# A change to a kernel

A Trainium2 kernel in Tile for eight cores. Each change is traced through the code before it is run; then its result is given, and at the end why.

## The reference

~~~python
import jax, jax.numpy as jnp
from jax import lax
import numpy as np
D_MODEL = 1024
BATCH = 1
SEQ = 1024
DEPTH = 2
N_A = DEPTH // 2
N_B = DEPTH - N_A
N_META = 16
A_EXPAND = 128
A_HEADS = D_MODEL // A_EXPAND
A_DV = D_MODEL // A_HEADS
A_CHUNK = 64
B_HEADS = 16
B_HDIM = D_MODEL // B_HEADS
Q_BLOCK = 128
FG_BIAS_INIT = 2.0
D_FF = ((8 * D_MODEL // 3 + 63) // 64) * 64
CONV_W = 3
EPS = 1e-6
kernel_name = "yoco_hgrn2_fox_hybrid"
def rmsnorm(x, g):
    xf = x.astype(jnp.float32)
    y = xf * lax.rsqrt(jnp.mean(xf * xf, axis=-1, keepdims=True) + EPS)
    return (y * g.astype(jnp.float32)).astype(x.dtype)
def causal_dwconv(u, w):
    C = u.shape[-1]
    return lax.conv_general_dilated(
        u, w[:, None, :].astype(u.dtype), window_strides=(1,),
        padding=[(CONV_W - 1, 0)], dimension_numbers=("NWC", "WIO", "NWC"),
        feature_group_count=C)
def conv_ffn(x, w_up, conv_w, w_down):
    u = causal_dwconv(x @ w_up, conv_w)
    gate, val = jnp.split(u, 2, axis=-1)
    return (jax.nn.silu(gate) * val) @ w_down
def gla_chunks(q, k, v, logf, s0):
    b = jnp.cumsum(logf, axis=3)
    b_last = b[..., -1:, :]
    q_in = q * jnp.exp(b)
    k_in = k * jnp.exp(-b)
    k_out = k * jnp.exp(b_last - b)
    C = q.shape[3]
    causal = jnp.tril(jnp.ones((C, C), dtype=bool))
    attn = jnp.where(causal, jnp.einsum("bhnck,bhnsk->bhncs", q_in, k_in), 0.0)
    o_intra = jnp.einsum("bhncs,bhnsv->bhncv", attn, v)
    dS = jnp.einsum("bhnck,bhncv->bhnkv", k_out, v)
    decay = jnp.exp(b_last[..., 0, :])
    def step(S, inp):
        d, ds = inp
        return d[..., :, None] * S + ds, S
    S_fin, S_in = lax.scan(step, s0, (jnp.moveaxis(decay, 2, 0), jnp.moveaxis(dS, 2, 0)))
    S_in = jnp.moveaxis(S_in, 0, 2)
    o_inter = jnp.einsum("bhnck,bhnkv->bhncv", q_in, S_in)
    return o_intra + o_inter, S_fin
def hgrn2_mixer(x, w_in, lb, head_gain, w_out):
    Bsz, T, _ = x.shape
    q, f_pre, i, g = jnp.split(x @ w_in, 4, axis=-1)
    f = lb + (1.0 - lb) * jax.nn.sigmoid(f_pre.astype(jnp.float32))
    logf = jnp.log(f)
    k = 1.0 - f
    def heads(t):
        return t.astype(jnp.float32).reshape(Bsz, T, A_HEADS, -1).transpose(0, 2, 1, 3)
    qh, kh, vh, lh = heads(q), heads(k), heads(i), heads(logf)
    def meta_part(t):
        return t[:, :, :N_META][:, :, None]
    def real_part(t):
        return t[:, :, N_META:].reshape(Bsz, A_HEADS, -1, A_CHUNK, t.shape[-1])
    s0 = jnp.zeros((Bsz, A_HEADS, A_EXPAND, A_DV), jnp.float32)
    o_meta, s_meta = gla_chunks(meta_part(qh), meta_part(kh), meta_part(vh), meta_part(lh), s0)
    o_real, _ = gla_chunks(real_part(qh), real_part(kh), real_part(vh), real_part(lh), s_meta)
    o = jnp.concatenate([o_meta.reshape(Bsz, A_HEADS, N_META, A_DV),
                         o_real.reshape(Bsz, A_HEADS, T - N_META, A_DV)], axis=2)
    o = o.transpose(0, 2, 1, 3)
    o = o * lax.rsqrt(jnp.mean(o * o, axis=-1, keepdims=True) + EPS)
    o = o * head_gain.astype(jnp.float32).reshape(A_HEADS, A_DV)
    o = o.reshape(Bsz, T, D_MODEL).astype(x.dtype) * jax.nn.silu(g)
    return o @ w_out
def shared_kv(h, kv_norm, kv_w, fg_b):
    Bsz, T, _ = h.shape
    proj = rmsnorm(h, kv_norm) @ kv_w
    k = proj[..., :D_MODEL].reshape(Bsz, T, B_HEADS, B_HDIM).transpose(0, 2, 1, 3)
    v = proj[..., D_MODEL:2 * D_MODEL].reshape(Bsz, T, B_HEADS, B_HDIM).transpose(0, 2, 1, 3)
    zf = proj[..., 2 * D_MODEL:].astype(jnp.float32) + fg_b.astype(jnp.float32)
    c = jnp.cumsum(jax.nn.log_sigmoid(zf), axis=1).transpose(0, 2, 1)
    return k, v, c
def fox_mixer(x, w_q, w_out, k, v, c):
    Bsz, T, _ = x.shape
    q = (x @ w_q).reshape(Bsz, T, B_HEADS, B_HDIM).transpose(0, 2, 1, 3)
    scale = 1.0 / np.sqrt(B_HDIM).astype(np.float32)
    bounds = [(0, N_META)] + [(N_META + n * Q_BLOCK, N_META + (n + 1) * Q_BLOCK)
                              for n in range((T - N_META) // Q_BLOCK)]
    outs = []
    for s, e in bounds:
        logits = jnp.einsum("bhqd,bhkd->bhqk", q[:, :, s:e], k[:, :, :e]).astype(jnp.float32) * scale
        logits = logits + (c[:, :, s:e, None] - c[:, :, None, :e])
        mask = jnp.arange(s, e)[:, None] >= jnp.arange(e)[None, :]
        p = jax.nn.softmax(jnp.where(mask, logits, -1e30), axis=-1)
        outs.append(jnp.einsum("bhqk,bhkd->bhqd", p.astype(v.dtype), v[:, :, :e]))
    o = jnp.concatenate(outs, axis=2).transpose(0, 2, 1, 3).reshape(Bsz, T, D_MODEL)
    return o @ w_out
def setup_float32(seed: int = 0) -> dict:
    key = jax.random.key(0)
    ks = jax.random.split(key, 16)
    D = D_MODEL
    def nrm(k, shape, scale):
        return jax.random.normal(k, shape, jnp.float32) * scale
    return {
        "x": nrm(ks[0], (BATCH, SEQ, D), 1.0),
        "meta_tokens": nrm(ks[1], (N_META, D), 1.0),
        "norm_gains": 1.0 + nrm(ks[2], (DEPTH, 4, D), 0.05),
        "a_w_in": nrm(ks[3], (N_A, D, 4 * D), D ** -0.5),
        "a_lb_logits": nrm(ks[4], (N_A + 1, D), 0.1),
        "a_head_norm": 1.0 + nrm(ks[5], (N_A, D), 0.05),
        "a_w_out": nrm(ks[6], (N_A, D, D), D ** -0.5),
        "kv_norm": 1.0 + nrm(ks[7], (D,), 0.05),
        "kv_w": nrm(ks[8], (D, 2 * D + B_HEADS), D ** -0.5),
        "fg_b": FG_BIAS_INIT + nrm(ks[9], (B_HEADS,), 0.1),
        "b_w_q": nrm(ks[10], (N_B, D, D), D ** -0.5),
        "b_w_out": nrm(ks[11], (N_B, D, D), D ** -0.5),
        "ffn_w_up": nrm(ks[12], (DEPTH, D, 2 * D_FF), D ** -0.5),
        "ffn_conv": nrm(ks[13], (DEPTH, CONV_W, 2 * D_FF), CONV_W ** -0.5),
        "ffn_w_down": nrm(ks[14], (DEPTH, D_FF, D), D_FF ** -0.5),
    }
def reference_float32(x, meta_tokens, norm_gains, a_w_in, a_lb_logits, a_head_norm, a_w_out,
              kv_norm, kv_w, fg_b, b_w_q, b_w_out, ffn_w_up, ffn_conv, ffn_w_down):
    Bsz = x.shape[0]
    meta = jnp.broadcast_to(meta_tokens[None].astype(x.dtype), (Bsz, N_META, D_MODEL))
    h = jnp.concatenate([meta, x], axis=1)
    lb_all = jnp.cumsum(jax.nn.softmax(a_lb_logits.astype(jnp.float32), axis=0), axis=0)
    k_sh = v_sh = c_sh = None
    for l in range(DEPTH):
        g = norm_gains[l]
        hn = rmsnorm(h, g[0])
        if l < N_A:
            mix = hgrn2_mixer(hn, a_w_in[l], lb_all[l], a_head_norm[l], a_w_out[l])
        else:
            if l == N_A:
                k_sh, v_sh, c_sh = shared_kv(h, kv_norm, kv_w, fg_b)
            j = l - N_A
            mix = fox_mixer(hn, b_w_q[j], b_w_out[j], k_sh, v_sh, c_sh)
        h = h + rmsnorm(mix, g[1])
        ff = conv_ffn(rmsnorm(h, g[2]), ffn_w_up[l], ffn_conv[l], ffn_w_down[l])
        h = h + rmsnorm(ff, g[3])
    return h[:, N_META:]
_drawn_inputs = setup_float32
def setup_float32(seed=0):
    import zlib
    import numpy as np
    out = dict(_drawn_inputs(seed))
    spreads = {}
    factors = {}
    for name, (base, spread) in spreads.items():
        noise = np.random.default_rng([zlib.crc32(name.encode()), seed]).standard_normal(out[name].shape)
        drawn = base * np.exp(spread * noise) if base else spread * noise
        out[name] = __import__('jax').numpy.asarray(drawn.astype(out[name].dtype))
    for name, factor in factors.items():
        out[name] = (out[name] * factor).astype(out[name].dtype)
    return out
def setup_inputs():
    return {k: jnp.asarray(v).astype(jnp.bfloat16) for k, v in setup_float32(0).items()}
def reference(**inputs):
    out = reference_float32(**{k: v.astype(jnp.float32) for k, v in inputs.items()})
    return jax.tree.map(lambda v: v.astype(jnp.bfloat16), out)
~~~

## The kernel

This version passes the check below. Parts that the changes do not touch are left out, as marked.

~~~python
from concourse import mybir
import concourse.bass as bass
AF = mybir.ActivationFunctionType
OP = mybir.AluOpType
BF = mybir.dt.bfloat16
F32 = mybir.dt.float32
GROUPS = [list(range(8))]
EPS = 1e-6
NEG = -1e30
MT = (128, 128, 88)
NTOK = (66, 64)
OFF = (2, 0)
def input_shard_spec():
    c8 = ("core_a", "core_b", "hbm")
    return {
        "meta_tokens": (c8, None),
        "a_lb_logits": (None, c8),
        "a_head_norm": (None, c8),
        "fg_b": (c8,),
        "b_w_q": (None, None, c8),
    }
def kernel(tc, ins, outs):
    nc = tc.nc
    V, S, P, T, SY = nc.vector, nc.scalar, nc.gpsimd, nc.tensor, nc.sync
    out = outs[0]
    pid = nc.sync.partition_id()
    import contextlib
    es = contextlib.ExitStack()
    with es:
        cst = es.enter_context(tc.sbuf_pool(name="cst", bufs=1))
        wts = es.enter_context(tc.sbuf_pool(name="wts", bufs=1))
        act = es.enter_context(tc.sbuf_pool(name="act", bufs=1))
        wk = es.enter_context(tc.sbuf_pool(name="wk", bufs=2))
# ... lines 34 to 36 left out
        def big():
            return pbig.tile([128, 1024], F32, name="big", tag="big")
        def mixp():
            return pmix.tile([128, 1024], F32, name="mix", tag="mix")
        def sm():
            return psm.tile([128, 512], F32, name="sm", tag="sm")
        def smb():
            return psm.tile([128, 1024], BF, name="smb", tag="sm")
        def wf(n=528, bufs=6):
            return wk.tile([128, n], F32, name="wf", tag="wf%d" % n, bufs=bufs)
        def wb(n=528, bufs=8):
            return wk.tile([128, n], BF, name="wb", tag="wb%d" % n, bufs=bufs)
        xr = []
        for w in range(2):
            t = wk.tile([128, 1024], BF, name="xr%d" % w, tag="scr", bufs=2)
            if w == 0:
                SY.dma_start(out=t[0:2, :], in_=ins["meta_tokens"][:, :])
            SY.dma_start(out=t[OFF[w]:NTOK[w], :], in_=ins["x"][0, bass.ds(pid * 64 + 512 * w, 64), :])
            xr.append(t)
        rows = cst.tile([128, 128], BF, name="rows")
        V.memset(rows[:], 0.0)
        SY.dma_start(out=rows[0:64, :], in_=ins["norm_gains"][:, :, :].rearrange("l i (k c) -> (l i k) c", c=128))
        SY.dma_start(out=rows[64:72, :], in_=ins["kv_norm"][:].rearrange("(k c) -> k c", c=128))
        SY.dma_start(out=rows[72:74, :], in_=ins["a_lb_logits"][:, :])
        SY.dma_start(out=rows[74:75, :], in_=ins["a_head_norm"][:, :])
        for half in range(2):
            for j in range(3):
                r0 = 75 + half * 18 + j * 6
                SY.dma_start(
                    out=rows[r0:r0 + 6, 0:MT[j]],
                    in_=ins["ffn_conv"][:, :, bass.ds(pid * 344 + (2752 * half + 128 * j), MT[j])].rearrange("l c n -> (l c) n"),
                )
        fgb = cst.tile([128, 2], BF, name="fgb")
        SY.dma_start(out=fgb[:], in_=ins["fg_b"][:].partition_broadcast(128))
        def load_cols(dst, src2d, c0, n):
            SY.dma_start(out=dst, in_=src2d[:, bass.ds(c0, n)].rearrange("(k p) n -> p k n", p=128))
        w_in = wts.tile([128, 8, 512], BF, name="w_in", tag="w_qkv")
        for j in (1, 3, 0, 2):
            load_cols(w_in[:, :, j * 128:(j + 1) * 128], ins["a_w_in"][0], pid * 128 + 1024 * j, 128)
        def load_wo(name, src):
            t = wts.tile([128, 8, 1024], BF, name=name, tag="w_o")
            for q in range(4):
                SY.dma_start(out=t[:, 2 * q:2 * q + 2, :], in_=src[256 * q:256 * q + 256, :].rearrange("(k p) n -> p k n", p=128))
            return t
        def load_up(l):
            t = wts.tile([128, 8, 688], BF, name="w_up%d" % l, tag="w_up")
            for half in range(2):
                load_cols(t[:, :, 344 * half:344 * half + 344], ins["ffn_w_up"][l], pid * 344 + 2752 * half, 344)
            return t
        def load_down(l):
            t = wts.tile([128, 8, 3, 1024], BF, name="w_dn%d" % l, tag="w_dn")
            src = ins["ffn_w_down"][l].rearrange("(s q) n -> q s n", q=344)
            for j in range(3):
                for hh in range(4):
                    SY.dma_start(out=t[0:MT[j], 2 * hh:2 * hh + 2, j, :], in_=src[128 * j:128 * j + MT[j], 2 * hh:2 * hh + 2, :])
            return t
        onesB = cst.tile([128, 128], BF, name="onesB")
        V.memset(onesB[:], 1.0)
        onesF = cst.tile([128, 128], F32, name="onesF")
        V.memset(onesF[:], 1.0)
        identF = cst.tile([128, 128], F32, name="identF")
        P.affine_select(out=identF[:], in_=onesF[:], pattern=[[-1, 128]], compare_op=OP.is_equal, fill=0.0, base=0, channel_multiplier=1)
        identB = cst.tile([128, 128], BF, name="identB")
        V.tensor_copy(out=identB[:], in_=identF[:])
        nhalf = cst.tile([128, 1], F32, name="nhalf")
        V.memset(nhalf[:], -0.5)
        epsc = cst.tile([128, 1], F32, name="epsc")
        V.memset(epsc[:], EPS)
        onec = cst.tile([128, 1], F32, name="onec")
        V.memset(onec[:], 1.0)
        maskA = cst.tile([128, 4, 128], BF, name="maskA")
        V.memset(maskA[:], 1.0)
        P.affine_select(out=maskA[:], in_=maskA[:], pattern=[[0, 4], [1, 128]], compare_op=OP.is_ge, fill=0.0, base=0, channel_multiplier=-1)
        V.memset(maskA[0:64, :, 64:128], 0.0)
        mscan = cst.tile([128, 528], F32, name="mscan")
        V.memset(mscan[:], 1.0)
        V.memset(mscan[:, 0:512].rearrange("p (c t) -> p c t", t=64)[:, :, 0:1], 0.0)
        V.memset(mscan[:, 512:513], 0.0)
        triU = cst.tile([128, 128], F32, name="triU")
        P.affine_select(out=triU[:], in_=onesF[:], pattern=[[1, 128]], compare_op=OP.is_ge, fill=0.0, base=0, channel_multiplier=-1)
        IS = cst.tile([128, 2, 128], BF, name="IS")
        mS = cst.tile([128, 2, 128], BF, name="mS")
        mT = cst.tile([128, 2, 128], BF, name="mT")
        V.memset(mS[:], 0.0)
        V.memset(mT[:], 0.0)
        for h in range(2):
            for e in range(2):
                sl = slice(64 * h, 64 * h + 64)
                V.tensor_copy(out=IS[sl, e, :], in_=identF[64 * e:64 * e + 64, :])
                P.affine_select(out=mS[sl, e, :], in_=mS[sl, e, :], pattern=[[-1, 128]], compare_op=OP.is_ge, fill=NEG, base=64 * e, channel_multiplier=1)
                P.affine_select(out=mT[sl, e, :], in_=mT[sl, e, :], pattern=[[1, 128]], compare_op=OP.is_ge, fill=NEG, base=-64 * e, channel_multiplier=-1)
        ps = smb()
        T.transpose(ps[:, 0:128], rows[:], identB[:])
        cols = cst.tile([128, 128], F32, name="cols")
        V.tensor_copy(out=cols[:], in_=ps[:, 0:128])
        def gcol(l, i, k):
            r = (l * 4 + i) * 8 + k
            return cols[:, r:r + 1]
        def convcol(l, tap, half, j):
            r = 75 + half * 18 + j * 6 + l * 3 + tap
            return cols[:MT[j], r:r + 1]
        V.tensor_scalar(out=cols[:, 93:111], in0=cols[:, 93:111], scalar1=0.5, scalar2=None, op0=OP.mult)
        lbt = cst.tile([128, 8], F32, name="lbt")
        V.tensor_tensor(out=lbt[:, 0:1], in0=cols[:, 72:73], in1=cols[:, 73:74], op=OP.subtract)
        S.activation(out=lbt[:, 1:2], in_=lbt[:, 0:1], func=AF.Tanh, scale=0.5)
        V.tensor_scalar(out=lbt[:, 2:3], in0=lbt[:, 1:2], scalar1=-0.25, scalar2=0.25, op0=OP.mult, op1=OP.add)
        V.tensor_scalar(out=lbt[:, 3:4], in0=lbt[:, 2:3], scalar1=-1.0, scalar2=None, op0=OP.mult)
        V.tensor_scalar(out=lbt[:, 4:5], in0=lbt[:, 2:3], scalar1=-1.0, scalar2=1.0, op0=OP.mult, op1=OP.add)
        V.tensor_scalar(out=lbt[:, 5:6], in0=cols[:, 74:75], scalar1=0.5, scalar2=None, op0=OP.mult)
        c1, c1n, c1m, hg = lbt[:, 2:3], lbt[:, 3:4], lbt[:, 4:5], lbt[:, 5:6]
        fgf = cst.tile([128, 2], F32, name="fgf")
        V.tensor_copy(out=fgf[:], in_=fgb[:])
        h = [act.tile([128, 8, NTOK[w]], F32, name="h%d" % w) for w in range(2)]
        xa = [act.tile([128, 8, 8, NTOK[w]], BF, name="xa%d" % w, tag="xa%d" % w) for w in range(2)]
        oS = [act.tile([128, 8, NTOK[w]], BF, name="oS%d" % w) for w in range(2)]
        oR = [act.tile([128, 8, NTOK[w]], BF, name="oR%d" % w) for w in range(2)]
        fS = [act.tile([128, 8, 3, NTOK[w]], BF, name="fS%d" % w) for w in range(2)]
        fR = [act.tile([128, 8, 3, NTOK[w]], BF, name="fR%d" % w) for w in range(2)]
        for w in range(2):
            P.memset(fS[w][:], 0.0)
        S_f = [act.tile([128, 128], F32, name="S_f%d" % i) for i in range(2)]
        V.memset(S_f[0][:], 0.0)
        def gather(dst, src, pat, w):
            with tc.collective(replica_groups=GROUPS, shared_outs=[dst], sems=1, stream="w%d" % w) as cc:
                (recv,) = cc.sems
                inc = cc.remote_dma_broadcast_einops(dst, src, remote_sem=recv, repeat=pat)
                cc.wait_inc(recv, inc, acquire=[dst])
        def alltoall(dst, src, pat, w):
            with tc.collective(replica_groups=GROUPS, shared_outs=[dst], sems=1, stream="w%d" % w) as cc:
                (recv,) = cc.sems
                inc = cc.remote_dma_broadcast_einops(dst, src, remote_sem=recv, rearrange=pat)
                cc.wait_inc(recv, inc, acquire=[dst])
        def rstd_bc(sq, n):
            p1 = sm()
            for k in range(8):
                T.matmul(p1[:n, 0:1], lhsT=sq[:, k, :], rhs=onesB[:, 0:1], start=(k == 0), stop=(k == 7))
            ms = wk.tile([128, 2], F32, name="ms", tag="ms", bufs=4)
            V.tensor_scalar(out=ms[:n, 0:1], in0=p1[:n, 0:1], scalar1=1.0 / 1024, scalar2=EPS, op0=OP.mult, op1=OP.add)
            P.tensor_tensor(out=ms[:n, 1:2], in0=ms[:n, 0:1], in1=nhalf[:n, :], op=OP.pow)
            p2 = sm()
            T.matmul(p2[:, 0:n], lhsT=ms[:n, 1:2].to_broadcast([n, 128]), rhs=identF[:n, 0:n], start=True, stop=True)
            return p2
        def kbc(p2, n):
            return p2[:, 0:n].unsqueeze(1).to_broadcast([128, 8, n])
        def norm_send_(w):
            n = NTOK[w]
            sq = wk.tile([128, 8, 66], BF, name="sqn", tag="sqn")[:, :, 0:n]
            S.activation(out=sq, in_=h[w][:], func=AF.Square)
            p2 = rstd_bc(sq, n)
            xh = wk.tile([128, 528], BF, name="xh", tag="xh")[:, 0:8 * n].rearrange("p (k n) -> p k n", n=n)
            V.tensor_tensor(out=xh, in0=h[w][:], in1=kbc(p2, n), op=OP.mult)
            gather(xa[w][:], xh, "R p k f -> S p R k f", w)
        def post_norm(w, mp, l, i):
            n = NTOK[w]
            sq = wk.tile([128, 8, 66], BF, name="sqn", tag="sqn")[:, :, 0:n]
            mg = wk.tile([128, 8, 66], F32, name="mg", tag="mg", bufs=3)[:, :, 0:n]
            for b in range(2):
                S.activation(out=sq[:, 4 * b:4 * b + 4, :], in_=mp[:, 512 * b:512 * b + 4 * n].rearrange("p (k n) -> p k n", n=n), func=AF.Square)
            for k in range(8):
                c0 = 512 * (k // 4) + (k % 4) * n
                S.activation(out=mg[:, k, :], in_=mp[:, c0:c0 + n], func=AF.Copy, scale=gcol(l, i, k))
            p2 = rstd_bc(sq, n)
            V.tensor_tensor(out=mg, in0=mg, in1=kbc(p2, n), op=OP.mult)
            V.tensor_tensor(out=h[w][:], in0=h[w][:], in1=mg, op=OP.add)
        def real(ap3, w):
            return ap3[:, :, OFF[w]:OFF[w] + 64]
        def stage0_(w):
            n = NTOK[w]
            pt = smb()
            for k in range(8):
                T.transpose(pt[:, k * n:(k + 1) * n], xr[w][:n, k * 128:(k + 1) * 128], identB[:n, :n])
            V.tensor_copy(out=h[w][:], in_=pt[:, 0:8 * n].rearrange("p (k n) -> p k n", n=n))
            norm_send_(w)
        def fold(wt, n0, n1, g0):
            for k in range(8):
                V.tensor_scalar(out=wt[:, k, n0:n1], in0=wt[:, k, n0:n1], scalar1=cols[:, g0 + k:g0 + k + 1], scalar2=None, op0=OP.mult)
        def proj(w, wt, c0, m, pt):
            for k in range(8):
                T.matmul(pt[:m, 0:512], lhsT=wt[:, k, c0:c0 + m], rhs=xa[w][:, :, k, OFF[w]:OFF[w] + 64], start=(k == 0), stop=(k == 7))
                if w == 0:
                    T.matmul(pt[:m, 512:528], lhsT=wt[:, k, c0:c0 + m], rhs=xa[0][:, :, k, 0:2], start=(k == 0), stop=(k == 7))
        def natural(pv, offs, w, wt, a, b, off_m, xm):
            for j in range(4):
                for k in range(8):
                    for e in range(2):
                        T.matmul(pv[64 * e:64 * e + 64, offs[j]:offs[j] + b - a], lhsT=xa[w][:, 2 * j + e, k, OFF[w]:OFF[w] + 64], rhs=wt[:, k, a:b],
                                 start=(k == 0), stop=(k == 7), skip_group_check=True)
            if w == 0:
                for k in range(8):
                    T.matmul(pv[0:16, off_m:off_m + b - a], lhsT=xm[:, k, :], rhs=wt[:, k, a:b], start=(k == 0), stop=(k == 7), skip_group_check=True)
        def meta_cols():
            xm = wk.tile([128, 8, 16], BF, name="xm")
            V.tensor_copy(out=xm[:].rearrange("p k (r t) -> p k r t", t=2), in_=xa[0][:, :, :, 0:2].rearrange("p r k t -> p k r t"))
            return xm
        Sb = {}
        state = {"s": 0}
        def stageA_(w):
            W = 528 if w == 0 else 512
# ... lines 235 to 271 left out
            vn = wk.tile([128, 640], BF, name="vn", bufs=2)
# ... lines 273 to 280 left out
            kn = wk.tile([128, 640], BF, name="kn", bufs=2)
# ... lines 282 to 293 left out
            Sw = wk.tile([128, 9, 128], BF, name="Sw", bufs=2)
            def step(pd, c0, decay, slot):
                s_in, s_out = S_f[state["s"]], S_f[1 - state["s"]]
                V.scalar_tensor_tensor(out=s_out[:], in0=s_in[:], scalar=decay, in1=pd[:, c0:c0 + 128], op0=OP.mult, op1=OP.add)
                state["s"] = 1 - state["s"]
                if slot is not None:
                    P.tensor_copy(out=slot, in_=s_out[:])
# ... lines 301 to 342 left out
        def stageC_(w, wo, l):
            n = NTOK[w]
            mp = mixp()
            for m in range(8):
                c0 = 512 * (m // 4) + (m % 4) * n
                for r in range(8):
                    T.matmul(mp[:, c0:c0 + n], lhsT=wo[:, r, m * 128:(m + 1) * 128], rhs=oR[w][:, r, :], start=(r == 0), stop=(r == 7))
            post_norm(w, mp, l, 1)
            norm_send_(w)
        halo = {}
        def stageD_(w, wu, l):
            W = 528 if w == 0 else 512
            for j in range(3):
                m = MT[j]
                y = []
                for half in range(2):
                    pu = big()
                    proj(w, wu, 344 * half + 128 * j, m, pu)
                    a = [wk.tile([128, 530], BF, name="ct", tag="ct", bufs=7) for _ in range(3)]
                    for tap in (2, 1, 0):
                        sft = 2 - tap
                        cc = convcol(l, tap, half, j)
                        eng_dve = (tap == 0 and half == 0)
                        pieces = [(16 if w == 0 else 0, 0, 512)]
                        if w == 0:
                            pieces.append((0, 512, 16))
                        for (d0, s0, ln_) in pieces:
                            if eng_dve:
                                V.tensor_scalar(out=a[tap][:m, d0 + sft:d0 + sft + ln_], in0=pu[:m, s0:s0 + ln_], scalar1=cc, scalar2=None, op0=OP.mult)
                            else:
                                S.activation(out=a[tap][:m, d0 + sft:d0 + sft + ln_], in_=pu[:m, s0:s0 + ln_], func=AF.Copy, scale=cc)
                        if sft:
                            hk = (l, j, half, tap)
                            if w == 0:
                                V.memset(a[tap][:m, 0:sft], 0.0)
                                ht = act.tile([128, 2], BF, name="halo_%d_%d_%d" % (j, half, tap), tag="halo_%d_%d_%d" % (j, half, tap))
                                V.tensor_copy(out=ht[:m, 0:sft], in_=a[tap][:m, 528:528 + sft])
                                halo[hk] = ht
                            else:
                                V.tensor_copy(out=a[tap][:m, 0:sft], in_=halo[hk][:m, 0:sft])
                    yy = wb()
                    V.tensor_tensor(out=yy[:m, :W], in0=a[2][:m, :W], in1=a[1][:m, :W], op=OP.add)
                    V.tensor_tensor(out=yy[:m, :W], in0=yy[:m, :W], in1=a[0][:m, :W], op=OP.add)
                    y.append(yy)
                th = wb()
                S.activation(out=th[:m, :W], in_=y[0][:m, :W], func=AF.Tanh, scale=0.5)
                pr = wb()
                V.tensor_tensor(out=pr[:m, :W], in0=y[0][:m, :W], in1=y[1][:m, :W], op=OP.mult)
                r0 = 16 if w == 0 else 0
                V.scalar_tensor_tensor(out=fS[w][:m, :, j, OFF[w]:OFF[w] + 64], in0=th[:m, r0:r0 + 512].rearrange("p (r t) -> p r t", t=64), scalar=1.0,
                                       in1=pr[:m, r0:r0 + 512].rearrange("p (r t) -> p r t", t=64), op0=OP.add, op1=OP.mult)
                if w == 0:
                    V.scalar_tensor_tensor(out=fS[w][:m, :, j, 0:2], in0=th[:m, 0:16].rearrange("p (r t) -> p r t", t=2), scalar=1.0,
                                           in1=pr[:m, 0:16].rearrange("p (r t) -> p r t", t=2), op0=OP.add, op1=OP.mult)
            alltoall(fR[w][:], fS[w][:], "R p S j f -> S p R j f", w)
        def stageE_(w, wd, l):
            n = NTOK[w]
            mp = mixp()
            for m in range(8):
                c0 = 512 * (m // 4) + (m % 4) * n
                for r in range(8):
                    for j in range(3):
                        T.matmul(mp[:, c0:c0 + n], lhsT=wd[:MT[j], r, j, m * 128:(m + 1) * 128], rhs=fR[w][:MT[j], r, j, :], start=(r == 0 and j == 0), stop=(r == 7 and j == 2))
            post_norm(w, mp, l, 3)
        qT = [act.tile([128, 528], BF, name="qT%d" % w) for w in range(2)]
        kT = act.tile([128, 1040], BF, name="kT")
        va = act.tile([128, 9, 2, 128], BF, name="va")
        P.memset(va[:], 1.0)
        lsum = act.tile([128, 12, 2], F32, name="lsum")
        V.memset(lsum[:, 0, :], 0.0)
        negc = act.tile([128, 9, 2], F32, name="negc")
        ncb = act.tile([128, 2, 1040], F32, name="ncb")
        m4 = [act.tile([128, 128], BF, name="m4_%d" % i) for i in range(2)]
        for t in m4:
            V.memset(t[:], 0.0)
        shr = [act.tile([128, 528], BF, name="shr%d" % w) for w in range(2)]
        def stageF_(w):
            pq = big()
            proj(w, w_kvq, 0, 128, pq)
            W = 528 if w == 0 else 512
            S.activation(out=qT[w][:, :W], in_=pq[:, :W], func=AF.Copy, scale=0.125)
# ... lines 424 to 438 left out
            z = wk.tile([128, 5, 2], F32, name="z")
# ... lines 440 to 446 left out
            zn = wk.tile([128, 5, 2], F32, name="zn")
# ... lines 448 to 450 left out
            ez = wk.tile([128, 5, 2], F32, name="ez")
            S.activation(out=ez[:, :nt, :], in_=zn[:, :nt, :], func=AF.Exp)
            lz = wk.tile([128, 5, 2], F32, name="lz")
            S.activation(out=lz[:, :nt, :], in_=ez[:, :nt, :], func=AF.Ln, bias=onec[:])
            ls = wk.tile([128, 5, 2], F32, name="ls")
# ... lines 456 to 471 left out
            for hh in range(2):
# ... lines 473 to 475 left out
                for j in range(4):
                    T.matmul(pb[:, 128 * j:128 * j + 128], lhsT=negc[:, t0 + j, hh:hh + 1].to_broadcast([128, 128]), rhs=identF[:], start=True, stop=True)
                S.activation(out=ncb[:, hh, 16 + 512 * w:528 + 512 * w], in_=pb[:, 0:512], func=AF.Copy)
                if w == 0:
                    S.activation(out=ncb[:, hh, 0:16], in_=pb[:, 512:528], func=AF.Copy)
        mrow = cst.tile([128, 1], F32, name="mrow")
        V.memset(mrow[:], 0.0)
        V.memset(mrow[0:16, :], 1.0)
        def stageG_(w):
            hs = [slice(0, 64), slice(64, 128)]
            tiles = ([-1] if w == 0 else []) + list(range(4))
            for i in tiles:
# ... lines 488 to 491 left out
                mx = wk.tile([128, 2], F32, name="mx", bufs=4)
# ... lines 493 to 497 left out
                dn = 128 if i >= 0 else 16
                def dst(hh, a, b):
                    return pss[hh][:nq, a:b] if a < 1024 else ext[hh][:nq, 0:b - a]
                for hh in range(2):
# ... lines 502 to 509 left out
                for hh in range(2):
                    n1 = min(nk, 1024)
                    scr = wk.tile([128, 1024], BF, name="scr", tag="scr", bufs=2)
                    V.tensor_tensor_reduce(out=scr[:nq, 0:n1], in0=pss[hh][:nq, 0:n1], in1=ncb[:nq, hh, 0:n1], scale=1.0, scalar=NEG, op0=OP.add, op1=OP.max, accum_out=mx[:nq, hh:hh + 1])
                    if ext is not None:
                        mx2 = wk.tile([128, 2], F32, name="mx2", bufs=2)
# ... lines 516 to 524 left out
            for kt in kts:
# ... lines 526 to 530 left out
                pt2 = wk.tile([128, 2, 528], BF, name="pt2", tag="mg", bufs=3)
# ... lines 532 to 548 left out
                if pm is not None:
                    pmm = wk.tile([128, 2, 16], BF, name="pmm")
# ... lines 551 to 561 left out
            W = 528 if w == 0 else 512
# ... lines 563 to 570 left out
        def stageZ_(w):
            hb = wk.tile([128, 528], BF, name="hb", tag="xh")[:, 0:512].rearrange("p (k n) -> p k n", n=64)
# ... lines 573 to 577 left out
            ob = wk.tile([128, 528], BF, name="ob", tag="sqn")[:, 0:512]
            V.tensor_copy(out=ob, in_=pt[:, 0:512])
            og = act.tile([128, 8, 512], BF, name="og%d" % w, tag="xa%d" % w)
# ... lines 581 to 583 left out
        def sc(fn):
            def run(w, *a):
                with nc.named_scope("%s%d" % (fn.__name__, w)):
                    return fn(w, *a)
            return run
        stage0, stageA, stageC, stageD, stageE, stageF, stageG, stageZ, norm_send = [sc(f) for f in (stage0_, stageA_, stageC_, stageD_, stageE_, stageF_, stageG_, stageZ_, norm_send_)]
        stage0(0)
        stage0(1)
        fold(w_in, 0, 512, 0)
        wo = load_wo("w_out", ins["a_w_out"][0])
        wu = load_up(0)
        wd = load_down(0)
        stageA(0)
        fold(wu, 0, 688, 16)
        stageC(0, wo, 0)
        stageA(1)
        w_kvq = wts.tile([128, 8, 386], BF, name="w_kvq", tag="w_qkv2")
        SY.dma_start(out=w_kvq[:, :, 0:128], in_=ins["b_w_q"][0].rearrange("(k p) n -> p k n", p=128))
        load_cols(w_kvq[:, :, 128:256], ins["kv_w"], pid * 128, 128)
        load_cols(w_kvq[:, :, 256:384], ins["kv_w"], pid * 128 + 1024, 128)
        load_cols(w_kvq[:, :, 384:386], ins["kv_w"], pid * 2 + 2048, 2)
        stageD(0, wu, 0)
        stageC(1, wo, 0)
        wo = load_wo("b_w_out", ins["b_w_out"][0])
        fold(w_kvq, 0, 128, 32)
        fold(w_kvq, 128, 386, 64)
        stageE(0, wd, 0)
        norm_send(0)
        stageD(1, wu, 0)
        wu = load_up(1)
        fold(wu, 0, 688, 48)
        stageF(0)
        stageE(1, wd, 0)
        norm_send(1)
        wd = load_down(1)
        stageG(0)
        stageF(1)
        stageC(0, wo, 1)
        stageG(1)
        stageD(0, wu, 1)
        stageC(1, wo, 1)
        stageE(0, wd, 1)
# ... lines 626 to 630 left out
~~~

## The check

Each version is built for the chip and then run in the instruction-level simulator with its race detector on. The run must end, and the outputs must be finite and agree with the reference within bounds. A version can fail by a data race, a semaphore race, a deadlock, NaN or inf, wrong values, a read of memory that it has not written, or a refusal by the build. The simulator fills memory that was never written with NaN and refuses most reads of bytes that still belong to an earlier tile. Tile gives a tile its slot at its first write; tiles of one tag take their slots in the order in which the code first writes them, while other ready work may be reordered; a deadlock over slots is found when the kernel is built.

## Change 1, to the kernel above

~~~diff
--- before.py
+++ after.py
@@ -19,9 +19,18 @@
         "fg_b": (c8,),
         "b_w_q": (None, None, c8),
     }
+class PE:
+    def __init__(self, eng):
+        self.eng, self.last = eng, None
+    def matmul(self, *a, **k):
+        self.last = self.eng.matmul(*a, **k)
+        return self.last
+    def transpose(self, *a, **k):
+        self.last = self.eng.transpose(*a, **k)
+        return self.last
 def kernel(tc, ins, outs):
     nc = tc.nc
-    V, S, P, T, SY = nc.vector, nc.scalar, nc.gpsimd, nc.tensor, nc.sync
+    V, S, P, T, SY = nc.vector, nc.scalar, nc.gpsimd, PE(nc.tensor), nc.sync
     out = outs[0]
     pid = nc.sync.partition_id()
     import contextlib
@@ -50,46 +59,55 @@
         for w in range(2):
             t = wk.tile([128, 1024], BF, name="xr%d" % w, tag="scr", bufs=2)
             if w == 0:
-                SY.dma_start(out=t[0:2, :], in_=ins["meta_tokens"][:, :])
+                S.dma_start(out=t[0:2, :], in_=ins["meta_tokens"][:, :])
             SY.dma_start(out=t[OFF[w]:NTOK[w], :], in_=ins["x"][0, bass.ds(pid * 64 + 512 * w, 64), :])
             xr.append(t)
-        rows = cst.tile([128, 128], BF, name="rows")
-        V.memset(rows[:], 0.0)
-        SY.dma_start(out=rows[0:64, :], in_=ins["norm_gains"][:, :, :].rearrange("l i (k c) -> (l i k) c", c=128))
-        SY.dma_start(out=rows[64:72, :], in_=ins["kv_norm"][:].rearrange("(k c) -> k c", c=128))
-        SY.dma_start(out=rows[72:74, :], in_=ins["a_lb_logits"][:, :])
-        SY.dma_start(out=rows[74:75, :], in_=ins["a_head_norm"][:, :])
-        for half in range(2):
-            for j in range(3):
-                r0 = 75 + half * 18 + j * 6
-                SY.dma_start(
-                    out=rows[r0:r0 + 6, 0:MT[j]],
-                    in_=ins["ffn_conv"][:, :, bass.ds(pid * 344 + (2752 * half + 128 * j), MT[j])].rearrange("l c n -> (l c) n"),
-                )
-        fgb = cst.tile([128, 2], BF, name="fgb")
-        SY.dma_start(out=fgb[:], in_=ins["fg_b"][:].partition_broadcast(128))
+        pend = []
+        def pump(n):
+            for _ in range(min(n, len(pend))):
+                d = pend.pop(0)()
+                if T.last is not None:
+                    tc.add_manual_dep(d.ins, T.last.ins.name, mybir.DependencyInfo(mybir.DependencyClass.Sync, mybir.DependencyReason.DATA), reason="paced weight load")
         def load_cols(dst, src2d, c0, n):
-            SY.dma_start(out=dst, in_=src2d[:, bass.ds(c0, n)].rearrange("(k p) n -> p k n", p=128))
+            return SY.dma_start(out=dst, in_=src2d[:, bass.ds(c0, n)].rearrange("(k p) n -> p k n", p=128))
         w_in = wts.tile([128, 8, 512], BF, name="w_in", tag="w_qkv")
         for j in (1, 3, 0, 2):
             load_cols(w_in[:, :, j * 128:(j + 1) * 128], ins["a_w_in"][0], pid * 128 + 1024 * j, 128)
         def load_wo(name, src):
             t = wts.tile([128, 8, 1024], BF, name=name, tag="w_o")
             for q in range(4):
-                SY.dma_start(out=t[:, 2 * q:2 * q + 2, :], in_=src[256 * q:256 * q + 256, :].rearrange("(k p) n -> p k n", p=128))
+                pend.append(lambda q=q: SY.dma_start(out=t[:, 2 * q:2 * q + 2, :], in_=src[256 * q:256 * q + 256, :].rearrange("(k p) n -> p k n", p=128)))
             return t
         def load_up(l):
             t = wts.tile([128, 8, 688], BF, name="w_up%d" % l, tag="w_up")
             for half in range(2):
-                load_cols(t[:, :, 344 * half:344 * half + 344], ins["ffn_w_up"][l], pid * 344 + 2752 * half, 344)
+                for q in range(2):
+                    pend.append(lambda half=half, q=q: SY.dma_start(out=t[:, 4 * q:4 * q + 4, 344 * half:344 * half + 344],
+                                in_=ins["ffn_w_up"][l, 512 * q:512 * q + 512, bass.ds(pid * 344 + 2752 * half, 344)].rearrange("(k p) n -> p k n", p=128)))
             return t
         def load_down(l):
             t = wts.tile([128, 8, 3, 1024], BF, name="w_dn%d" % l, tag="w_dn")
             src = ins["ffn_w_down"][l].rearrange("(s q) n -> q s n", q=344)
-            for j in range(3):
-                for hh in range(4):
-                    SY.dma_start(out=t[0:MT[j], 2 * hh:2 * hh + 2, j, :], in_=src[128 * j:128 * j + MT[j], 2 * hh:2 * hh + 2, :])
+            for hh in range(4):
+                for j in range(3):
+                    pend.append(lambda j=j, hh=hh: SY.dma_start(out=t[0:MT[j], 2 * hh:2 * hh + 2, j, :], in_=src[128 * j:128 * j + MT[j], 2 * hh:2 * hh + 2, :]))
             return t
+        def load_kvq():
+            t = wts.tile([128, 8, 386], BF, name="w_kvq", tag="w_qkv2")
+            pend.append(lambda: SY.dma_start(out=t[:, :, 0:128], in_=ins["b_w_q"][0].rearrange("(k p) n -> p k n", p=128)))
+            pend.append(lambda: load_cols(t[:, :, 128:256], ins["kv_w"], pid * 128, 128))
+            pend.append(lambda: load_cols(t[:, :, 256:384], ins["kv_w"], pid * 128 + 1024, 128))
+            pend.append(lambda: load_cols(t[:, :, 384:386], ins["kv_w"], pid * 2 + 2048, 2))
+            return t
+        rows = wk.tile([128, 528], BF, name="rows", tag="wb528", bufs=8)[:, 0:128]
+        rows2 = wk.tile([128, 530], BF, name="rows2", tag="ct", bufs=7)[:, 0:128]
+        V.memset(rows[:], 0.0)
+        V.memset(rows2[:], 0.0)
+        S.dma_start(out=rows[0:64, :], in_=ins["norm_gains"][:, :, :].rearrange("l i (k c) -> (l i k) c", c=128))
+        S.dma_start(out=rows[64:72, :], in_=ins["kv_norm"][:].rearrange("(k c) -> k c", c=128))
+        S.dma_start(out=rows[72:74, :], in_=ins["a_lb_logits"][:, :])
+        S.dma_start(out=rows[74:75, :], in_=ins["a_head_norm"][:, :])
+        fgb = cst.tile([128, 2], BF, name="fgb")
         onesB = cst.tile([128, 128], BF, name="onesB")
         V.memset(onesB[:], 1.0)
         onesF = cst.tile([128, 128], F32, name="onesF")
@@ -105,57 +123,69 @@
         onec = cst.tile([128, 1], F32, name="onec")
         V.memset(onec[:], 1.0)
         maskA = cst.tile([128, 4, 128], BF, name="maskA")
-        V.memset(maskA[:], 1.0)
-        P.affine_select(out=maskA[:], in_=maskA[:], pattern=[[0, 4], [1, 128]], compare_op=OP.is_ge, fill=0.0, base=0, channel_multiplier=-1)
-        V.memset(maskA[0:64, :, 64:128], 0.0)
         mscan = cst.tile([128, 528], F32, name="mscan")
-        V.memset(mscan[:], 1.0)
-        V.memset(mscan[:, 0:512].rearrange("p (c t) -> p c t", t=64)[:, :, 0:1], 0.0)
-        V.memset(mscan[:, 512:513], 0.0)
         triU = cst.tile([128, 128], F32, name="triU")
-        P.affine_select(out=triU[:], in_=onesF[:], pattern=[[1, 128]], compare_op=OP.is_ge, fill=0.0, base=0, channel_multiplier=-1)
         IS = cst.tile([128, 2, 128], BF, name="IS")
         mS = cst.tile([128, 2, 128], BF, name="mS")
         mT = cst.tile([128, 2, 128], BF, name="mT")
-        V.memset(mS[:], 0.0)
-        V.memset(mT[:], 0.0)
-        for h in range(2):
-            for e in range(2):
-                sl = slice(64 * h, 64 * h + 64)
-                V.tensor_copy(out=IS[sl, e, :], in_=identF[64 * e:64 * e + 64, :])
-                P.affine_select(out=mS[sl, e, :], in_=mS[sl, e, :], pattern=[[-1, 128]], compare_op=OP.is_ge, fill=NEG, base=64 * e, channel_multiplier=1)
-                P.affine_select(out=mT[sl, e, :], in_=mT[sl, e, :], pattern=[[1, 128]], compare_op=OP.is_ge, fill=NEG, base=-64 * e, channel_multiplier=-1)
-        ps = smb()
-        T.transpose(ps[:, 0:128], rows[:], identB[:])
         cols = cst.tile([128, 128], F32, name="cols")
-        V.tensor_copy(out=cols[:], in_=ps[:, 0:128])
+        cols2 = cst.tile([128, 128], F32, name="cols2")
+        lbt = cst.tile([128, 8], F32, name="lbt")
+        c1, c1n, c1m, hg = lbt[:, 2:3], lbt[:, 3:4], lbt[:, 4:5], lbt[:, 5:6]
+        fgf = cst.tile([128, 2], F32, name="fgf")
         def gcol(l, i, k):
             r = (l * 4 + i) * 8 + k
             return cols[:, r:r + 1]
         def convcol(l, tap, half, j):
-            r = 75 + half * 18 + j * 6 + l * 3 + tap
-            return cols[:MT[j], r:r + 1]
-        V.tensor_scalar(out=cols[:, 93:111], in0=cols[:, 93:111], scalar1=0.5, scalar2=None, op0=OP.mult)
-        lbt = cst.tile([128, 8], F32, name="lbt")
-        V.tensor_tensor(out=lbt[:, 0:1], in0=cols[:, 72:73], in1=cols[:, 73:74], op=OP.subtract)
-        S.activation(out=lbt[:, 1:2], in_=lbt[:, 0:1], func=AF.Tanh, scale=0.5)
-        V.tensor_scalar(out=lbt[:, 2:3], in0=lbt[:, 1:2], scalar1=-0.25, scalar2=0.25, op0=OP.mult, op1=OP.add)
-        V.tensor_scalar(out=lbt[:, 3:4], in0=lbt[:, 2:3], scalar1=-1.0, scalar2=None, op0=OP.mult)
-        V.tensor_scalar(out=lbt[:, 4:5], in0=lbt[:, 2:3], scalar1=-1.0, scalar2=1.0, op0=OP.mult, op1=OP.add)
-        V.tensor_scalar(out=lbt[:, 5:6], in0=cols[:, 74:75], scalar1=0.5, scalar2=None, op0=OP.mult)
-        c1, c1n, c1m, hg = lbt[:, 2:3], lbt[:, 3:4], lbt[:, 4:5], lbt[:, 5:6]
-        fgf = cst.tile([128, 2], F32, name="fgf")
-        V.tensor_copy(out=fgf[:], in_=fgb[:])
+            r = half * 18 + j * 6 + l * 3 + tap
+            return cols2[:MT[j], r:r + 1]
+        def consts1():
+            ps = smb()
+            T.transpose(ps[:, 0:128], rows[:], identB[:])
+            V.tensor_copy(out=cols[:], in_=ps[:, 0:128])
+            V.tensor_tensor(out=lbt[:, 0:1], in0=cols[:, 72:73], in1=cols[:, 73:74], op=OP.subtract)
+            S.activation(out=lbt[:, 1:2], in_=lbt[:, 0:1], func=AF.Tanh, scale=0.5)
+            V.tensor_scalar(out=lbt[:, 2:3], in0=lbt[:, 1:2], scalar1=-0.25, scalar2=0.25, op0=OP.mult, op1=OP.add)
+            V.tensor_scalar(out=lbt[:, 3:4], in0=lbt[:, 2:3], scalar1=-1.0, scalar2=None, op0=OP.mult)
+            V.tensor_scalar(out=lbt[:, 4:5], in0=lbt[:, 2:3], scalar1=-1.0, scalar2=1.0, op0=OP.mult, op1=OP.add)
+            V.tensor_scalar(out=lbt[:, 5:6], in0=cols[:, 74:75], scalar1=0.5, scalar2=None, op0=OP.mult)
+            V.memset(maskA[:], 1.0)
+            P.affine_select(out=maskA[:], in_=maskA[:], pattern=[[0, 4], [1, 128]], compare_op=OP.is_ge, fill=0.0, base=0, channel_multiplier=-1)
+            V.memset(maskA[0:64, :, 64:128], 0.0)
+            V.memset(mscan[:], 1.0)
+            V.memset(mscan[:, 0:512].rearrange("p (c t) -> p c t", t=64)[:, :, 0:1], 0.0)
+            V.memset(mscan[:, 512:513], 0.0)
+            for w in range(2):
+                V.memset(fS[w][:, :, 2, :], 0.0)
+            V.memset(S_f[0][:], 0.0)
+        def consts2():
+            for half in range(2):
+                for j in range(3):
+                    r0 = half * 18 + j * 6
+                    SY.dma_start(out=rows2[r0:r0 + 6, 0:MT[j]], in_=ins["ffn_conv"][:, :, bass.ds(pid * 344 + (2752 * half + 128 * j), MT[j])].rearrange("l c n -> (l c) n"))
+            SY.dma_start(out=fgb[:], in_=ins["fg_b"][:].partition_broadcast(128))
+        def consts3():
+            ps = smb()
+            T.transpose(ps[:, 0:128], rows2[:], identB[:])
+            V.tensor_copy(out=cols2[:], in_=ps[:, 0:128])
+            V.tensor_scalar(out=cols2[:, 18:36], in0=cols2[:, 18:36], scalar1=0.5, scalar2=None, op0=OP.mult)
+            V.tensor_copy(out=fgf[:], in_=fgb[:])
+            P.affine_select(out=triU[:], in_=onesF[:], pattern=[[1, 128]], compare_op=OP.is_ge, fill=0.0, base=0, channel_multiplier=-1)
+            V.memset(mS[:], 0.0)
+            V.memset(mT[:], 0.0)
+            for h in range(2):
+                for e in range(2):
+                    sl = slice(64 * h, 64 * h + 64)
+                    V.tensor_copy(out=IS[sl, e, :], in_=identF[64 * e:64 * e + 64, :])
+                    P.affine_select(out=mS[sl, e, :], in_=mS[sl, e, :], pattern=[[-1, 128]], compare_op=OP.is_ge, fill=NEG, base=64 * e, channel_multiplier=1)
+                    P.affine_select(out=mT[sl, e, :], in_=mT[sl, e, :], pattern=[[1, 128]], compare_op=OP.is_ge, fill=NEG, base=-64 * e, channel_multiplier=-1)
         h = [act.tile([128, 8, NTOK[w]], F32, name="h%d" % w) for w in range(2)]
         xa = [act.tile([128, 8, 8, NTOK[w]], BF, name="xa%d" % w, tag="xa%d" % w) for w in range(2)]
         oS = [act.tile([128, 8, NTOK[w]], BF, name="oS%d" % w) for w in range(2)]
         oR = [act.tile([128, 8, NTOK[w]], BF, name="oR%d" % w) for w in range(2)]
         fS = [act.tile([128, 8, 3, NTOK[w]], BF, name="fS%d" % w) for w in range(2)]
         fR = [act.tile([128, 8, 3, NTOK[w]], BF, name="fR%d" % w) for w in range(2)]
-        for w in range(2):
-            P.memset(fS[w][:], 0.0)
         S_f = [act.tile([128, 128], F32, name="S_f%d" % i) for i in range(2)]
-        V.memset(S_f[0][:], 0.0)
         def gather(dst, src, pat, w):
             with tc.collective(replica_groups=GROUPS, shared_outs=[dst], sems=1, stream="w%d" % w) as cc:
                 (recv,) = cc.sems
@@ -178,26 +208,33 @@
             return p2
         def kbc(p2, n):
             return p2[:, 0:n].unsqueeze(1).to_broadcast([128, 8, n])
-        def norm_send_(w):
+        def norm_send_(w, g0=None):
             n = NTOK[w]
-            sq = wk.tile([128, 8, 66], BF, name="sqn", tag="sqn")[:, :, 0:n]
-            S.activation(out=sq, in_=h[w][:], func=AF.Square)
-            p2 = rstd_bc(sq, n)
-            xh = wk.tile([128, 528], BF, name="xh", tag="xh")[:, 0:8 * n].rearrange("p (k n) -> p k n", n=n)
-            V.tensor_tensor(out=xh, in0=h[w][:], in1=kbc(p2, n), op=OP.mult)
-            gather(xa[w][:], xh, "R p k f -> S p R k f", w)
+            with tc.high_priority():
+                sq = wk.tile([128, 8, 66], BF, name="sqn", tag="sqn")[:, :, 0:n]
+                S.activation(out=sq, in_=h[w][:], func=AF.Square)
+                src = h[w][:]
+                if g0 is not None:
+                    src = wk.tile([128, 8, 66], F32, name="mg", tag="mg", bufs=3)[:, :, 0:n]
+                    V.tensor_tensor(out=src, in0=h[w][:], in1=cols[:, g0:g0 + 8].unsqueeze(2).to_broadcast([128, 8, n]), op=OP.mult)
+                p2 = rstd_bc(sq, n)
+                xh = wk.tile([128, 528], BF, name="xh", tag="xh")[:, 0:8 * n].rearrange("p (k n) -> p k n", n=n)
+                V.tensor_tensor(out=xh, in0=src, in1=kbc(p2, n), op=OP.mult)
+                gather(xa[w][:], xh, "R p k f -> S p R k f", w)
         def post_norm(w, mp, l, i):
             n = NTOK[w]
-            sq = wk.tile([128, 8, 66], BF, name="sqn", tag="sqn")[:, :, 0:n]
-            mg = wk.tile([128, 8, 66], F32, name="mg", tag="mg", bufs=3)[:, :, 0:n]
-            for b in range(2):
-                S.activation(out=sq[:, 4 * b:4 * b + 4, :], in_=mp[:, 512 * b:512 * b + 4 * n].rearrange("p (k n) -> p k n", n=n), func=AF.Square)
-            for k in range(8):
-                c0 = 512 * (k // 4) + (k % 4) * n
-                S.activation(out=mg[:, k, :], in_=mp[:, c0:c0 + n], func=AF.Copy, scale=gcol(l, i, k))
-            p2 = rstd_bc(sq, n)
-            V.tensor_tensor(out=mg, in0=mg, in1=kbc(p2, n), op=OP.mult)
-            V.tensor_tensor(out=h[w][:], in0=h[w][:], in1=mg, op=OP.add)
+            with tc.high_priority():
+                sq = wk.tile([128, 8, 66], BF, name="sqn", tag="sqn")[:, :, 0:n]
+                mg = wk.tile([128, 8, 66], F32, name="mg", tag="mg", bufs=3)[:, :, 0:n]
+                for b in range(2):
+                    S.activation(out=sq[:, 4 * b:4 * b + 4, :], in_=mp[:, 512 * b:512 * b + 4 * n].rearrange("p (k n) -> p k n", n=n), func=AF.Square)
+                g0 = (l * 4 + i) * 8
+                for b in range(2):
+                    V.tensor_tensor(out=mg[:, 4 * b:4 * b + 4, :], in0=mp[:, 512 * b:512 * b + 4 * n].rearrange("p (k n) -> p k n", n=n),
+                                    in1=cols[:, g0 + 4 * b:g0 + 4 * b + 4].unsqueeze(2).to_broadcast([128, 4, n]), op=OP.mult)
+                p2 = rstd_bc(sq, n)
+                V.tensor_tensor(out=mg, in0=mg, in1=kbc(p2, n), op=OP.mult)
+                V.tensor_tensor(out=h[w][:], in0=h[w][:], in1=mg, op=OP.add)
         def real(ap3, w):
             return ap3[:, :, OFF[w]:OFF[w] + 64]
         def stage0_(w):
@@ -215,6 +252,8 @@
                 T.matmul(pt[:m, 0:512], lhsT=wt[:, k, c0:c0 + m], rhs=xa[w][:, :, k, OFF[w]:OFF[w] + 64], start=(k == 0), stop=(k == 7))
                 if w == 0:
                     T.matmul(pt[:m, 512:528], lhsT=wt[:, k, c0:c0 + m], rhs=xa[0][:, :, k, 0:2], start=(k == 0), stop=(k == 7))
+                if k in (3, 7):
+                    pump(1)
         def natural(pv, offs, w, wt, a, b, off_m, xm):
             for j in range(4):
                 for k in range(8):
@@ -347,8 +386,10 @@
                 c0 = 512 * (m // 4) + (m % 4) * n
                 for r in range(8):
                     T.matmul(mp[:, c0:c0 + n], lhsT=wo[:, r, m * 128:(m + 1) * 128], rhs=oR[w][:, r, :], start=(r == 0), stop=(r == 7))
+                if m % 2:
+                    pump(1)
             post_norm(w, mp, l, 1)
-            norm_send_(w)
+            norm_send_(w, (l * 4 + 2) * 8)
         halo = {}
         def stageD_(w, wu, l):
             W = 528 if w == 0 else 512
@@ -403,18 +444,23 @@
                 for r in range(8):
                     for j in range(3):
                         T.matmul(mp[:, c0:c0 + n], lhsT=wd[:MT[j], r, j, m * 128:(m + 1) * 128], rhs=fR[w][:MT[j], r, j, :], start=(r == 0 and j == 0), stop=(r == 7 and j == 2))
+                pump(1)
             post_norm(w, mp, l, 3)
+        mrow = cst.tile([128, 1], F32, name="mrow")
+        def consts4():
+            P.memset(va[:], 1.0)
+            V.memset(lsum[:, 0, :], 0.0)
+            for t in m4:
+                V.memset(t[:], 0.0)
+            V.memset(mrow[:], 0.0)
+            V.memset(mrow[0:16, :], 1.0)
         qT = [act.tile([128, 528], BF, name="qT%d" % w) for w in range(2)]
         kT = act.tile([128, 1040], BF, name="kT")
         va = act.tile([128, 9, 2, 128], BF, name="va")
-        P.memset(va[:], 1.0)
         lsum = act.tile([128, 12, 2], F32, name="lsum")
-        V.memset(lsum[:, 0, :], 0.0)
         negc = act.tile([128, 9, 2], F32, name="negc")
         ncb = act.tile([128, 2, 1040], F32, name="ncb")
         m4 = [act.tile([128, 128], BF, name="m4_%d" % i) for i in range(2)]
-        for t in m4:
-            V.memset(t[:], 0.0)
         shr = [act.tile([128, 528], BF, name="shr%d" % w) for w in range(2)]
         def stageF_(w):
             pq = big()
@@ -478,9 +524,6 @@
                 S.activation(out=ncb[:, hh, 16 + 512 * w:528 + 512 * w], in_=pb[:, 0:512], func=AF.Copy)
                 if w == 0:
                     S.activation(out=ncb[:, hh, 0:16], in_=pb[:, 512:528], func=AF.Copy)
-        mrow = cst.tile([128, 1], F32, name="mrow")
-        V.memset(mrow[:], 0.0)
-        V.memset(mrow[0:16, :], 1.0)
         def stageG_(w):
             hs = [slice(0, 64), slice(64, 128)]
             tiles = ([-1] if w == 0 else []) + list(range(4))
@@ -589,34 +632,33 @@
         stage0, stageA, stageC, stageD, stageE, stageF, stageG, stageZ, norm_send = [sc(f) for f in (stage0_, stageA_, stageC_, stageD_, stageE_, stageF_, stageG_, stageZ_, norm_send_)]
         stage0(0)
         stage0(1)
+        consts1()
+        consts2()
         fold(w_in, 0, 512, 0)
         wo = load_wo("w_out", ins["a_w_out"][0])
         wu = load_up(0)
         wd = load_down(0)
         stageA(0)
-        fold(wu, 0, 688, 16)
+        consts3()
         stageC(0, wo, 0)
         stageA(1)
-        w_kvq = wts.tile([128, 8, 386], BF, name="w_kvq", tag="w_qkv2")
-        SY.dma_start(out=w_kvq[:, :, 0:128], in_=ins["b_w_q"][0].rearrange("(k p) n -> p k n", p=128))
-        load_cols(w_kvq[:, :, 128:256], ins["kv_w"], pid * 128, 128)
-        load_cols(w_kvq[:, :, 256:384], ins["kv_w"], pid * 128 + 1024, 128)
-        load_cols(w_kvq[:, :, 384:386], ins["kv_w"], pid * 2 + 2048, 2)
+        w_kvq = load_kvq()
+        consts4()
         stageD(0, wu, 0)
         stageC(1, wo, 0)
         wo = load_wo("b_w_out", ins["b_w_out"][0])
+        stageE(0, wd, 0)
+        norm_send(0)
         fold(w_kvq, 0, 128, 32)
         fold(w_kvq, 128, 386, 64)
-        stageE(0, wd, 0)
-        norm_send(0)
         stageD(1, wu, 0)
         wu = load_up(1)
-        fold(wu, 0, 688, 48)
         stageF(0)
         stageE(1, wd, 0)
         norm_send(1)
         wd = load_down(1)
         stageG(0)
+        pump(99)
         stageF(1)
         stageC(0, wo, 1)
         stageG(1)
~~~

### Trace

1. The hunks, in order.
- `class PE` wraps `nc.tensor`; `T` becomes the wrapper, and `T.last` records the latest matmul or transpose.
- Loads: `meta_tokens` and gain rows move to the ACT queue. `pend`/`pump` are new. `load_wo` (4 closures), `load_up` (4), `load_down` (12) and `load_kvq` (4) become queued. `rows` moves to tag `wb528`, and `rows2` is new on tag `ct`.
- Constants move into `consts1`, `consts2` and `consts3`; `cols2` is new and `convcol` is re-based. The `fS` memset is narrowed to `j = 2`.
- `norm_send_` gains `g0`, an `mg` tile and `tc.high_priority()`. `post_norm` uses two Vector multiplies for eight Scalar copies.
- `proj`, `stageC_` and `stageE_` call `pump`. `consts4` takes the `va`, `lsum`, `m4` and `mrow` setup.
- The driver drops two `fold(wu, ...)` calls, moves the `w_kvq` folds, and adds `pump(99)`.

2. Wrapper. Every printed `T.` call is `matmul` or `transpose`, and both are forwarded with all arguments. `T.last.ins.name` needs a returned object with `.ins`, as does `d.ins`; the printed lines do not contradict it. `load_cols` now has `return`, so the kvq lambdas give `pump` an instruction.

3. Does each weight get its load, in code order, before its first reader? stageA_ and stageF_ are partly left out, so their `proj` calls cannot be counted. `w_in` has four 128-column blocks, and three through `proj` is the likely reading, at two pumps each.
- Queue at the start: wo 4, up 4, down 12, total 20.
- stageA(0): 6 pumps, giving wo 4 and up 2. stageC(0) reads all of `wo`, which is loaded.
- stageC(0): m = 1, 3, 5, 7, so 4 pumps: up 2, down 2.
- stageA(1): 6 pumps, down 8 of 12. `load_kvq` appends 4; 8 remain.
- stageD(0): the first `proj` reads `wu`, complete. Three j times two halves make 6 projs, so 12 pumps empty the queue.
- stageC(1): nothing queued. `load_wo` for layer 1 queues 4.
- stageE(0): `wd` complete; 8 pumps, of which 4 load the new `wo`.
- The `w_kvq` folds find kvq loaded.
- stageD(1): queue empty, old `wu` read. `load_up(1)` queues 4. stageF(0) prints one proj at least, so 2 or more pumps; stageE(1) has 8 more.
- `load_down(1)` queues 12; `pump(99)` drains them before stageF(1).

4. How thin is that margin? With two projs in stageA, 4 pumps still load `wo` before stageC(0). The total by the end of stageD(0) is then 4+4+4+12 = 24, exactly 20+4. Only a single proj per stageA would leave weights unwritten, and `w_in` holding four blocks makes that improbable, though the lines are unseen.

5. Closures: do late-bound names matter? `q`, `half`, `j` and `hh` are defaults. `t`, `src` and `l` are locals of one call each. In `consts3`, `for h in range(2)` makes `h` local to that function, so the list `h` is not overwritten. Queued `load_up`: `t[:, 4q:4q+4]` receives rows 512q to 512q+511, so k = 4q+i holds rows 128(4q+i)+p, the same layout as before. `pid` comes from `nc.sync`, and all loads that use it remain on `SY`; the loads moved to `S` use none.

6. Slots of reloaded weights. The new `w_o` tile is first written in stageE(0), after stageC(1), the last reader of the old one. `w_up1` is first written in stageF(0), after stageD(1). `w_dn1` is first written after stageE(1). Each previous tile has all its readers earlier in the code.

7. Can the manual edge form a cycle? The dependent is `d.ins` and the target is the latest PE instruction, traced earlier; the related `issue_after` edge runs from the later instruction to the earlier one in the same way. At stageA(0), k = 3, a `wo` load waits for a matmul that reads only `w_in` and `xa`. In stageE(0), a `wo` load waits for a stageE matmul reading `wd` and `fR`, loaded earlier. No target reads the bytes its dependent writes. The manual edge of a paced load blocks later work on the SP queue only behind older PE work. Every edge points backwards, so no cycle.

8. `rows` and `rows2`. Both are memset before their DMAs, so the transposes read no unwritten bytes. `rows` is read in `consts1`, before stageA, then its `wb528` slot frees. `rows2` holds one of 7 `ct` slots until `consts3`, before stageD(0), the only printed `ct` user. Rows 0:64, 64:72, 72:74 and 74:75 keep their columns. `convcol` now peaks at 18+12+3+2 = 35, inside the 36 rows written. The 0.5 factor on 18:36 is the old 93:111 minus 75: half 1, as before.

9. Constants moved later: does a reader come first? stage0 calls `norm_send_(w)` with `g0=None`, so `cols` is not read there. `fold(w_in, ...)` follows `consts1`, as do `maskA`, `mscan`, `lbt` and `S_f[0]`. `consts2` fills `fgb`, and `consts3` reads it. `triU`, `IS`, `mS` and `mT` are filled after stageA(0). Their names and the hidden code fit stageF and stageG; whether stageA_ reads any is in left-out lines. `consts4` precedes stageF, so `va`, `lsum`, `m4` and `mrow` are ready.

10. `fS` narrowed to `fS[w][:, :, 2, :]`. For j = 0 and 1, m = 128, and stageD writes all eight destinations, tokens `OFF[w]` to `OFF[w]+64`, plus 0:2 for w = 0. That is 66 or 64 columns, the whole block. For j = 2 only 88 partitions are written by stageD; the memset gives the other 40 zeros. `alltoall` therefore sends only written bytes.

11. Gains. The old folds were `fold(wu, 0, 688, 16)` and `48`. `(l * 4 + 2) * 8` gives 16 and 48. Feature 128k+p lies at column g0+k, partition p, matching `cols[:, g0:g0 + 8].unsqueeze(2)`. `sq` is still taken from ungained `h`, so the rms is unchanged. `norm_send(0)` and `norm_send(1)` pass no gain and serve stageF, whose `w_kvq` is folded by 32 and 64. Gains are applied once on each path.

12. `post_norm`. In-operand `mp[:, 512b:512b+4n]` is [128, 4, n] in PSUM; the second is SBUF, so only one PSUM tensor input, as the Trainium skill's PSUM page requires of VectorE. The output is fp32 in SBUF. The Scalar Squares read the same banks; Tile orders two engines on a bank. In `norm_send_`, `src` is SBUF and `kbc(p2)` is PSUM: also one.

13. Tag `mg`, 3 slots. A stageC now takes one in `post_norm` and one in `norm_send_`. The first is finished by the add into `h`, before the second is needed. `pt2` shares the tag at 2·528·2 = 2112 bytes, equal to 8·66·4. First writes follow code order, and an older holder never needs a younger one. High priority changes order among ready work but not dependencies. The gathers use the same per-w stream, and all eight cores run one schedule.

14. Space: `cst` loses `rows` (256 bytes) and gains `cols2` (512 bytes), a growth of 256 bytes per partition; the total cannot be formed from the printed lines.

15. Weighing. No printed line yields a fault. The riskiest new access is stageC(0) reading `wo`, whose four loads are emitted only by stageA's projs; `if k in (3, 7): pump(1)` with at least two projs closes it. Residual doubt lies in unseen stageA_ lines and in `high_priority` around the collectives. The forecast is a pass.

Verdict before the run: it passes the check (chance of passing: 82 in 100).

### Result

The version passed the check.

## Why change 1 passed

A near version gave wrong values:

~~~text
AssertionError: relative error 6.124386e-02 > 2e-2
assert 0.061243858027882556 < 0.02
~~~

From that version to this one:

~~~diff
--- before.py
+++ after.py
@@ -390,5 +390,5 @@
                     pump(1)
             post_norm(w, mp, l, 1)
-            norm_send_(w)
+            norm_send_(w, (l * 4 + 2) * 8)
         halo = {}
         def stageD_(w, wu, l):
~~~

The change deletes both `fold(wu, ...)` calls, which multiplied the up-projection weights by the gain of norm 2, and moves that gain to the activations. The place where this could most easily break is the call at the end of `stageC_`. The line that keeps it right is `norm_send_(w, (l * 4 + 2) * 8)`: for l = 0 and 1 it gives columns 16 and 48, the same as the deleted `fold(wu, 0, 688, 16)` and `fold(wu, 0, 688, 48)`. Inside `norm_send_`, `src` becomes `h` times `cols[:, g0:g0 + 8]`, while `sq` is still taken from `h` without the gain, so the rms is unchanged. `norm_send(0)` and `norm_send(1)` pass no gain because `w_kvq` is still folded.

The near version had `norm_send_(w)` there. `g0` stayed None, `src` was plain `h`, and no fold of `wu` remained, so both feed-forward layers ran without the gain of norm 2, drawn as 1.0 plus 0.05 times a normal. Nothing is unwritten or unordered by that, so the run ended with finite values and the message `relative error 6.124386e-02 > 2e-2`. The rule comes from the reference: `conv_ffn(rmsnorm(h, g[2]), ...)`.

On a chip. No chip run of this version is shown, and a pass in the simulator leaves that open.

The trace in hindsight. The forecast was right. Step 11 decided it: it recomputed 16 and 48 and found each gain applied once, which is exactly what the near version lacks. Step 15 ranked another place as riskiest, the paced `wo` load; the run settles that doubt, since an unloaded weight would have been refused or given NaN.

One statement is false. Step 8 says "before stageD(0), the only printed `ct` user"; stageD is also called as `stageD(1, wu, 0)` and `stageD(0, wu, 1)`, so stageD_ is the printed user besides `rows2` itself, though stageD(0, wu, 0) is its first call.

Steps 3 and 4 rested on a guess at the projections in stageA_, and step 9 on left-out lines. The pass also settles the doubt about `high_priority` around the gathers in the simulator.

To carry over. When a scale folded into weights is moved to the activations, check for every reader of those weights that the scale is applied exactly once, with the same column index per layer, and that the norm's statistic is still taken before the scale.
